# A change to a kernel

A Trainium2 kernel in raw Bass. Each change is traced through the code before it is run; then its result is given, and at the end why.

## The inputs

From the reference program:

~~~python
D_MODEL = 1024
BATCH = 1
SEQ = 2048
DEPTH = 1
PL_DIM = 256
MIX_WIDTH = D_MODEL
DIFF_WIDTH = MIX_WIDTH // 2
RWKV_WIDTH = MIX_WIDTH - DIFF_WIDTH
DIFF_HEAD_DIM = 64
DIFF_HEADS = DIFF_WIDTH // (2 * DIFF_HEAD_DIM)
RWKV_HEAD = 64
RWKV_HEADS = RWKV_WIDTH // RWKV_HEAD
D_DECAY_LORA = 64
D_AAA_LORA = 64
D_GATE_LORA = 160
IN_COLS = 3 * DIFF_WIDTH + 3 * RWKV_WIDTH
ROPE_THETA = 10000.0
Q_BLOCK = 128
NORM_EPS = 1e-6
SUBLN_EPS = 1e-5
GN_EPS = 64e-5
N_GROUPS = 4
EXPERTS_PER_GROUP = 8
N_EXPERTS = N_GROUPS * EXPERTS_PER_GROUP
TOP_K = 2
D_EXPERT = 512
MOE_BLOCK = 128
MAX_POS_OFFSET = 1024
kernel_name = "hymba_diffattn_rwkv7_hmoe_block"
~~~

The reference program's inputs, by name, type and shape:

~~~text
x: float32 [1, 2048, 1024]
p: float32 [1, 1, 2048, 256]
positions: int32 [1, 2048]
attn_norm_g: float32 [1, 1024]
w_in: float32 [1, 1024, 3072]
q_norm_g: float32 [1, 64]
k_norm_g: float32 [1, 64]
lambda_q1: float32 [1, 64]
lambda_k1: float32 [1, 64]
lambda_q2: float32 [1, 64]
lambda_k2: float32 [1, 64]
diff_out_g: float32 [1, 128]
mu_rkv: float32 [1, 3, 512]
mu_wag: float32 [1, 3, 1024]
w0: float32 [1, 512]
w_lora_a: float32 [1, 1024, 64]
w_lora_b: float32 [1, 64, 512]
a0: float32 [1, 512]
a_lora_a: float32 [1, 1024, 64]
a_lora_b: float32 [1, 64, 512]
g_lora_a: float32 [1, 1024, 160]
g_lora_b: float32 [1, 160, 512]
k_k: float32 [1, 512]
k_a: float32 [1, 512]
r_k: float32 [1, 8, 64]
gn_w: float32 [1, 512]
gn_b: float32 [1, 512]
w_out: float32 [1, 1024, 1024]
moe_norm_g: float32 [1, 1024]
w_group: float32 [1, 1024, 4]
w_expert_router: float32 [1, 4, 1024, 8]
w_gate: float32 [1, 32, 1024, 512]
w_up: float32 [1, 32, 1024, 512]
w_down: float32 [1, 32, 512, 1024]
w_pl: float32 [1, 256, 1024]
pl_norm_g: float32 [1, 1024]
pl_gate_norm_g: float32 [1, 1024]
w_pl_gate: float32 [1, 1024, 1024]
~~~

## The kernel

This version passes the check below. Parts that the changes do not touch are left out, as marked.

~~~python
import math
from contextlib import ExitStack, nullcontext
import numpy as np
import concourse.bass as bass
from concourse import mybir
F32 = mybir.dt.float32
I32 = mybir.dt.int32
BF16 = mybir.dt.bfloat16
U32 = mybir.dt.uint32
ALU = mybir.AluOpType
ACT = mybir.ActivationFunctionType
AX = mybir.AxisListType
P = 128
SEQ, D = 2048, 1024
TILES = SEQ // P
KD = D // P
# ... lines 17 to 25 left out
BANK = 512
F32R = mybir.dt.float32r
PARTS = ((0, 0), (0, 1), (1, 0))
# ... lines 29 to 35 left out
    order = []
# ... lines 37 to 58 left out
        sb = lambda n, s, d=F32: ctx.enter_context(nc.sbuf_tensor(n, s, d))
        sems = []
        def sem(name):
            sems.append(t["semctx"].enter_context(nc.semaphore(name)))
            return sems[-1]
# ... lines 64 to 69 left out
        hT = [sb(f"hnT{s}", [P, KD, P + 1]) for s in range(2)]
# ... lines 71 to 87 left out
        turns = by_sin[:, 0:8, :].rearrange("p a b -> p (a b)").rearrange("p (t f) -> p t f", t=TILES)
        ang = by_cos[:, 0:8, :].rearrange("p a b -> p (a b)").rearrange("p (t f) -> p t f", t=TILES)
        half_pi = sb("half_pi", [P, 1])
        pT = ps("p_hT", [P, 2, BANK]); pZ = ps("p_z", [P, BANKS, BANK]); pL = ps("p_l1", [P, BANK]); pLT = ps("p_l1T", [P, BANK])
        x_in = [sem(f"A_x_in{s}") for s in range(2)]
        w_raw = [sem(f"A_w_raw{n}") for n in range(W_PIECES)]
        w_high = sem("A_w_high"); w_low = sem("A_w_low")
# ... lines 95 to 98 left out
        hT_psum = sem("A_hT_psum"); hTa = sem("A_hT_lo"); hTd = sem("A_hT_hi"); h_high = sem("A_h_high"); h_low = sem("A_h_low")
# ... lines 100 to 588 left out
def phase_attention(nc, t, ident, spent=()):
# ... lines 590 to 611 left out
    with ExitStack() as ctx:
        sb = lambda n, s, d=F32: ctx.enter_context(nc.sbuf_tensor(n, s, d))
        sem = lambda n: t["semctx"].enter_context(nc.semaphore(n))
        ps = lambda n, s: ctx.enter_context(nc.psum_tensor(n, s, F32))
# ... lines 616 to 650 left out
            def load(h, a, b):
                n = part(h, a)
                sp.dma_start(kT[:, h, a:b, :], rows_of("kT", h, a, b)).then_inc(k_in[n], 16)
                sp.dma_start(qT[:, h, a:b, :], rows_of("qT", h, a, b)).then_inc(k_in[n], 16)
                sp.dma_start(v[:, h, a:b, :], rows_of("v", h, a, b)).then_inc(v_in[n], 16)
# ... lines 656 to 883 left out
        self.sem, self.at = sem, {n: k + 1 for k, n in enumerate(names)}
# ... lines 885 to 898 left out
PREP_JOBS = ("cum", "pc", "T0", "T1", "T2", "T3")
# ... lines 900 to 906 left out
MAIN_JOBS = [n for n in PE_JOBS if n not in PREP_JOBS]
BANKS = 6
CHUNKS = (slice(0, CK), slice(CK, 2 * CK))
def phase_rwkv(nc, t, ident):
    with ExitStack() as ctx:
        sb = lambda n, s, d=F32: ctx.enter_context(nc.sbuf_tensor(n, s, d))
        sem = lambda n: t["semctx"].enter_context(nc.semaphore(n))
# ... lines 914 to 931 left out
        S = [two(f"c_S{k}", [P, 4, DH]) for k in range(2)]
# ... lines 933 to 936 left out
        ps = ctx.enter_context(nc.psum_tensor("p_ring", [P, 8, BANK], F32))
# ... lines 938 to 947 left out
        def steps(eng, body):
            body(-1, 1, {"prep"}, None)
            body(0, 0, {"main", "prep"}, None)
            with eng.Fori(0, (TILES - 2) // 2) as j:
                body(j * 2 + 1, 1, {"main", "tail", "prep"}, j)
                body(j * 2 + 2, 0, {"main", "tail", "prep"}, j)
            body(TILES - 1, 1, {"main", "tail"}, None)
            body(TILES, 0, {"tail"}, None)
# ... lines 956 to 967 left out
            def load(i, s):
                sp.dma_start(z[s][:], t["zr"][bass.ds(i * P + 1, P), :]).then_inc(z_in[s], 16)
                sp.dma_start(rkv[s][:], t["zr"][bass.ds(i * P, P), :]).then_inc(z_in[s], 16)
                sp.dma_start(sig[s][:], t["lo"][0, bass.ds(i * P, P), :]).then_inc(z_in[s], 16)
                sp.dma_start(a[s][:], t["lo"][1, bass.ds(i * P, P), :]).then_inc(z_in[s], 16)
# ... lines 973 to 977 left out
            def step(i, s, what, j):
                if "tail" in what:
                    sp.wait_ge(PO.sem, PO.value("out", i))
                    sp.dma_start(t["mix"][bass.ds((i - 1) * P, P), RW:2 * RW], yo[:]).then_inc(o_out, 16)
                    if "prep" in what:
                        sp.dma_start(g[1 - s][:], t["lo"][2, bass.ds((i + 1) * P, P), :]).then_inc(g_in[1 - s], 16)
# ... lines 984 to 1060 left out
                    pool.wait_ge(AC.sem, AC.value("P", i))
# ... lines 1062 to 1411 left out
def half(f):
# ... lines 1413 to 1415 left out
GROUPS, PER_GROUP = 4, 8
EXPERTS = GROUPS * PER_GROUP
DX = 512
# ... lines 1419 to 1425 stand in the diff
    body(0, 0)
    body(1, 1)
    with eng.Fori(1, n // 2 - 1) as j:
        body(j * 2, 0)
        body(j * 2 + 1, 1)
    body(n - 2, 0)
# ... lines 1432 to 1440 stand in the diff
    return nc.vector.tensor_tensor(low, src, high, ALU.subtract)
def matmul_split(nc, out, lhsT, rhs, steps, start=True, stop=True):
# ... lines 1443 to 1447 left out
class Rsqrt:
# ... lines 1449 to 1455 left out
    def __call__(self, out, total, i, done):
        pool = self.pool
        if known(i) != 0:
            pool.wait_ge(done, i)
# ... lines 1460 to 1464 left out
def phase_out(nc, t, ident, logits):
    with ExitStack() as ctx:
        sb = lambda n, s, d=F32: ctx.enter_context(nc.sbuf_tensor(n, s, d))
        sem = lambda n: t["semctx"].enter_context(nc.semaphore(n))
# ... lines 1469 to 1472 left out
        h2 = [sb(f"d_h2{s}", [P, D]) for s in range(2)]; x1 = [sb(f"d_x1{s}", [P, D]) for s in range(2)]
        zeros = sb("d_zeros", [P, D]); ss = sb("d_ss", [P, 2]); rstd = sb("d_rstd", [P, 2])
        ps = lambda n, s: ctx.enter_context(nc.psum_tensor(n, s, F32))
        p_mT = ps("pd_mixT", [P, 2, BANK]); p_o = ps("pd_out", [P, 2, BANK]); p_hT = ps("pd_h2T", [P, 2, BANK]); p_l = ps("pd_logits", [P, BANK])
        s_w = [sem(f"D_w_out{h}") for h in range(2)]; w_high = sem("D_w_high"); w_low = sem("D_w_low"); s_par = sem("D_params")
# ... lines 1478 to 1480 left out
        hT_psum = sem("D_h2T_psum"); hT_a = sem("D_h2T_lo"); hT_d = sem("D_h2T_hi"); lg_psum = sem("D_logits_psum"); lg_sb = sem("D_logits")
        passed = sem("D_passed")
# ... lines 1483 to 1525 left out
            def step(i, s):
                pool.wait_ge(ss_done, i + 1)
                pool.sem_inc(passed, 1)
                rsqrt(rstd[:, s:s + 1], ss[:, s:s + 1], i, rstd_done)
            first_pairs_last(pool, TILES, step)
        @block.scalar
        def _(act):
# ... lines 1533 to 1535 left out
            def copy_hT(i):
                act.wait_ge(hT_psum, i + 1)
                nc.scalar.copy(h2T[:, 0:4, :], p_hT[:, 0, :].rearrange("p (k n) -> p k n", k=4)).then_inc(hT_a, 1)
            copy_mT(0, 0)
            for h in range(2):
                half = slice(h * BANK, (h + 1) * BANK)
                act.wait_ge(s_w[h], 16)
                split_high(nc, w2[0][:, :, half], w_sb[:, :, half]).then_inc(w_high, 1)
            def step(i, s):
                if known(i) != TILES - 1:
                    copy_mT(i + 1, 1 - s)
                if known(i) != 0:
                    copy_hT(i - 1)
                act.wait_ge(x1_done, i + 1)
                if known(i) is None or i >= 2:
                    act.wait_ge(h2_out[s], 8 * (i - s))
                    act.wait_ge(hT_psum, i - 1)
                nc.scalar.activation(h2[s][:], x1[s][:], ACT.Square, accum_out=ss[:, s:s + 1]).then_inc(ss_done, 1)
# ... lines 1554 to 1556 left out
        def _(dve):
            def copy_mT(i, s):
                dve.wait_ge(mT_a, i + 1)
                flat = lambda k: mixT[s][k][:].rearrange("p (a k) n -> p a (k n)", a=2)
                split_low(nc, flat(1), p_mT[:], flat(0)).then_inc(mT_d, 1)
            def copy_hT(i):
                dve.wait_ge(hT_psum, i + 1)
                nc.vector.tensor_copy(h2T[:, 4:8, :], p_hT[:, 1, :].rearrange("p (k n) -> p k n", k=4)).then_inc(hT_d, 1)
# ... lines 1565 to 1568 left out
            for h in range(2):
                half = slice(h * BANK, (h + 1) * BANK)
                dve.wait_ge(w_high, h + 1)
                split_low(nc, w2[1][:, :, half], w_sb[:, :, half], w2[0][:, :, half]).then_inc(w_low, 1)
            def step(i, s):
# ... lines 1574 to 1580 left out
                for h in range(2):
                    dve.wait_ge(out_done, i * 2 + (h + 1))
                    half = slice(h * BANK, (h + 1) * BANK)
# ... lines 1584 to 1596 left out
        def _(pe):
# ... lines 1598 to 1618 left out
            def step(i, s):
                pe.wait_ge(mT_a, i + 1)
                pe.wait_ge(mT_d, i + 1)
                for h in range(2):
                    if known(i) != 0:
                        pe.wait_ge(x1_half[h], i)
                    pe.wait_ge(w_low, h + 1)
                    matmul_split(nc, p_o[:, h, :], lambda part, k: mixT[s][part][:, k, :],
                                 lambda part, k: w2[part][:, k, h * BANK:(h + 1) * BANK], KD).then_inc(out_done, 1)
# ... lines 1628 to 1631 left out
                if known(i) != 0:
                    route(i - 1)
# ... lines 1634 to 1640 stand in the diff
        E = EXPERTS
        g8 = sb("r_group_logits", [P, TILES, 8]); gmax = sb("r_group_max", [P, TILES, 8]); gidx = sb("r_group_idx", [P, TILES, 8], U32)
# ... lines 1643 to 1647 left out
        oh = [sb(f"r_onehot{k}", [P, TILES, E]) for k in range(2)]; both = sb("r_both", [P, TILES, E])
        before = sb("r_before", [P, P]); ones = sb("r_ones", [P, P])
# ... lines 1650 to 1657 stand in the diff
        used = sb("r_used", [1, E]); bend1 = sb("r_bend1", [1, E]); turn = sb("r_turn", [1, E])
        order_f = sb("r_order_f", [1, E]); ends_f = sb("r_ends_f", [1, E])
# ... lines 1660 to 1663 left out
        s_oh = sem("R_onehots"); s_rk = sem("R_ranks"); s_ohs = sem("R_row_onehots"); s_ids = sem("R_ids")
# ... lines 1665 to 1674 stand in the diff
            pool.iota(tok_i[:], [[P, TILES]], base=0, channel_multiplier=1)
            pool.memset(ids[:, BLOCKS:BLOCKS + 1], 0)
# ... lines 1677 to 1682 left out
            pool.sem_inc(s_c, 1)
# ... lines 1684 to 1690 left out
        def _(pe):
            pe.wait_ge(s_c, 1)
            pe.wait_ge(s_oh, 1)
            flat = both[:].rearrange("p t e -> p (t e)")
# ... lines 1695 to 1702 left out
        def _(dve):
# ... lines 1704 to 1804 left out
            for q in range(4):
# ... lines 1806 to 1809 left out
                dve.sem_inc(s_ohs, 1)
# ... lines 1811 to 1816 stand in the diff
            dve.drain()
# ... lines 1818 to 1824 left out
            v.tensor_tensor_scan(bend1[:], ones[0:1, 0:E], ends_f[:], 0.0, ALU.mult, ALU.max)
            v.tensor_copy(order[:], order_f[:])
# ... lines 1827 to 1838 stand in the diff
            tt(past[:], past[:], used[:].unsqueeze(1).broadcast_to(sB), ALU.mult)
# ... lines 1840 to 2043 stand in the diff
        pe_in = [sb(f"f_p{s}", [P, PL]) for s in range(2)]; pT = [[sb(f"f_pT{s}{k}", [P, PL // P, P], F32R) for k in range(2)] for s in range(2)]
        x1 = [sb(f"f_x1{s}", [P, D]) for s in range(2)]; x2 = [sb(f"f_x2{s}", [P, D]) for s in range(2)]; hg = sb("f_hg", [P, D]); hgT = [sb(f"f_hgT{k}", [P, KD, P], F32R) for k in range(2)]
        wq2 = [sb(f"f_w_gate{k}", [P, KD, D], F32R) for k in range(2)]; wp2 = [sb(f"f_w_pl{k}", [P, PL // P, D], F32R) for k in range(2)]
        junk = sb("f_junk", [P, D]); junk2 = sb("f_junk2", [P, D], mybir.dt.bfloat16); gate = sb("f_gate", [P, D]); pl = [sb(f"f_pl{s}", [P, D]) for s in range(2)]; out = [sb(f"f_out{s}", [P, D]) for s in range(2)]
        ss = sb("f_ss", [P, 2]); rstd = sb("f_rstd", [P, 2]); pss = sb("f_pl_ss", [P, 2]); prstd = sb("f_pl_rstd", [P, 2])
        ps = lambda n, s: ctx.enter_context(nc.psum_tensor(n, s, F32))
        p_hT = ps("pf_hgT", [P, 2, BANK]); p_g = ps("pf_gate", [P, 2, BANK]); p_pT = ps("pf_pT", [P, BANK]); p_pl = ps("pf_pl", [P, 2, BANK])
        x1_in = [sem(f"F_x1_in{s}") for s in range(2)]; s_wp = sem("F_w_pl"); s_par = [sem(f"F_gain{k}") for k in range(2)]; p_in = [sem(f"F_p_in{s}") for s in range(2)]
        y_in = [sem(f"F_y_in{s}") for s in range(2)]; part = sem("F_x2_part"); x2_done = sem("F_x2"); ss_done = sem("F_ss"); rstd_done = sem("F_rstd"); hg_done = sem("F_hg")
        hT_psum = sem("F_hgT_psum"); hT_a = sem("F_hgT_lo"); hT_d = sem("F_hgT_hi"); pT_psum = sem("F_pT_psum"); pT_a = sem("F_pT_high"); pT_sb = sem("F_pT_low"); w_high = sem("F_w_high"); w_low = sem("F_w_low")
        g_psum = sem("F_gate_psum"); gate_done = sem("F_gate"); pl_psum = sem("F_pl_psum"); pss_done = sem("F_pl_ss"); prstd_done = sem("F_pl_rstd")
        pl_read = sem("F_pl_read"); out_done = sem("F_out_ready"); stored = [sem(f"F_store{s}") for s in range(2)]; idx_ready = sem("F_idx"); passed = sem("F_passed")
        block = ctx.enter_context(nc.Block())
        @block.sync
        def _(sp):
            def load_p(i, s):
                sp.dma_start(pe_in[s][:], t["p"][bass.ds(i * P, P), :]).then_inc(p_in[s], 16)
# ... lines 2061 to 2069 left out
            def step(i, s):
                if known(i) is None or i < TILES - 2:
                    sp.wait_ge(pT_psum, i + 1)
                    load_p(i + 2, s)
                    sp.wait_ge(x2_done, i + 1)
                    load_x1(i + 2, s)
                sp.wait_ge(out_done, i + 1)
                sp.dma_start(t["out"][bass.ds(i * P, P), :], out[s][:]).then_inc(stored[s], 16)
# ... lines 2078 to 2081 left out
        def _(pool):
            rsqrt = Rsqrt(pool, sb, "f_rsqrt", sem("F_rsqrt"))
            rsqrt_pl = Rsqrt(pool, sb, "f_rsqrt_pl", sem("F_rsqrt_pl"))
            def gather(i, s):
                if known(i) is None or i >= 2:
                    pool.wait_ge(x2_done, i - 1)
                pool.sem_inc(passed, 1)
                for k in range(2):
                    pool.tensor_copy(idx[s][k][:], dest[:, k, bass.ds(i, 1)]).then_inc(idx_ready, 1)
                pool.wait_ge(idx_ready, i * 2 + 2)
                pool.sem_inc(passed, 1)
                for k in range(2):
                    pool.indirect_dma_start(y[s][k][:], None, t["y"], bass.IndirectOffsetOnAxis(ap=idx[s][k][:], axis=0)).then_inc(y_in[s], 16)
# ... lines 2095 to 2106 left out
            def step(i, s, more=True):
                if more:
                    gather(i + 2, s)
                if known(i) != TILES - 1:
                    norm(i + 1, 1 - s)
                    norm_pl(i + 1, 1 - s)
# ... lines 2113 to 2118 left out
        def _(act):
# ... lines 2120 to 2123 left out
            def copy_hT(i):
                act.wait_ge(hT_psum, i + 1)
                split_high(nc, hgT[0][:].rearrange("p (a k) n -> p a (k n)", a=2), p_hT[:]).then_inc(hT_a, 1)
            def copy_pT(i, s):
                act.wait_ge(pT_psum, i + 1)
                split_high(nc, pT[s][0][:].rearrange("p k n -> p (k n)"), p_pT[:, 0:PL]).then_inc(pT_a, 1)
# ... lines 2130 to 2135 left out
            copy_pT(1, 1)
            act.wait_ge(s_wp, 16)
# ... lines 2138 to 2144 stand in the diff
            def step(i, s):
                if known(i) != TILES - 1:
                    square(i + 1, 1 - s)
                act.wait_ge(g_psum, i + 1)
                act.wait_ge(out_done, i)
                nc.scalar.activation(gate[:].rearrange("p (a n) -> p a n", a=2), p_g[:], ACT.Sigmoid).then_inc(gate_done, 1)
                if known(i) != TILES - 1:
                    copy_hT(i + 1)
                    if known(i) is None or i < TILES - 2:
                        copy_pT(i + 2, s)
                    square_pl(i + 1, 1 - s)
            first_pairs_last(act, TILES, step)
        @block.vector
        def _(dve):
# ... lines 2159 to 2171 left out
            def copy_hT(i):
                dve.wait_ge(hT_a, i + 1)
                flat = lambda k: hgT[k][:].rearrange("p (a k) n -> p a (k n)", a=2)
                split_low(nc, flat(1), p_hT[:], flat(0)).then_inc(hT_d, 1)
            def copy_pT(i, s):
                dve.wait_ge(pT_a, i + 1)
                flat = lambda k: pT[s][k][:].rearrange("p k n -> p (k n)")
                split_low(nc, flat(1), p_pT[:, 0:PL], flat(0)).then_inc(pT_sb, 1)
# ... lines 2180 to 2193 left out
            dve.wait_ge(w_high, 1)
            split_low(nc, wp2[1][:], wp[:], wp2[0][:]).then_inc(w_low, 1)
# ... lines 2196 to 2202 stand in the diff
            copy_hT(0)
            dve.wait_ge(s_par[1], 16)
            def step(i, s):
                if known(i) != 0:
                    finish(i - 1, 1 - s)
                if known(i) != TILES - 1:
                    combine(i + 1, 1 - s)
                norm_pl(i, s)
                if known(i) != TILES - 1:
                    make_hg(i + 1, 1 - s)
                    copy_hT(i + 1)
                    if known(i) is None or i < TILES - 2:
                        copy_pT(i + 2, s)
# ... lines 2216 to 2256 left out
def block_kernel(nc, a):
    with ExitStack() as ctx:
        sb = lambda n, s, d=F32: ctx.enter_context(nc.sbuf_tensor(n, s, d))
# ... lines 2260 to 2262 left out
        t["semctx"] = ctx
# ... lines 2264 to 2266 left out
        ident = sb("ident", [P, P])
        phase_constants(nc, t, ident)
        with ExitStack() as early:
            t["semctx"] = early
            spent = phase_project(nc, t, ident)
            t["semctx"] = ctx
# ... lines 2273 to 2290 stand in the diff
          "w_pl", "pl_norm_g", "pl_gate_norm_g", "w_pl_gate"]
# ... lines 2292 to 2305 left out
~~~

## The check

Each version is built for the chip and then run in the instruction-level simulator with its race detector on. The run must end, and the outputs must be finite and agree with the reference within bounds. A version can fail by a data race, a semaphore race, a deadlock, NaN or inf, wrong values, a read of memory that it has not written, or a refusal by the build. The simulator fills memory that was never written with NaN and refuses most reads of bytes that still belong to an earlier tile.

## Change 1, to the kernel above

~~~diff
--- before.py
+++ after.py
@@ -1419,7 +1419,10 @@
 KX = DX // P
 BLOCKS = 2 * SEQ // P + EXPERTS
 SLOTS = 3
-PRELOADED = SLOTS - 1
+DOWN_SLOTS = 2
+PRELOADED = 2
+RING = 4
+GRAIN = 2 * DX
 LOW = -3e38
 PL = 256
 def first_pairs_last(eng, n, body):
@@ -1432,9 +1435,12 @@
     body(n - 1, 1)
 def known(i):
     return i if isinstance(i, int) else None
-def load_expert(sp, t, weights, e, s, w_in):
-    for w, name in zip(weights, ("w_gate", "w_up", "w_down")):
-        sp.dma_start(w[:, s], t[name][bass.ds(e, 1)].rearrange("o (k p) n -> p (o k) n", p=P)).then_inc(w_in[s], 16)
+def gu_slot(turn):
+    return (turn + 1) % SLOTS
+def gu_loads(turn):
+    return sum(gu_slot(n) == gu_slot(turn) for n in range(turn + 1))
+def load_matrix(sp, t, dst, name, e, landed):
+    sp.dma_start(dst, t[name][bass.ds(e, 1)].rearrange("o (k p) n -> p (o k) n", p=P)).then_inc(landed, 16)
 def split_high(nc, high, src):
     return nc.scalar.copy(high, src)
 def split_low(nc, low, src, high):
@@ -1634,7 +1640,7 @@
             first_pairs_last(pe, TILES, step)
             h2_transposes(TILES - 1, (TILES - 1) % 2)
             route(TILES - 1)
-def phase_route(nc, t, logits, wts, dest, ids, tab, ends, order, weights, w_in, scratch):
+def phase_route(nc, t, logits, wts, dest, ids, tab, ends, order, wgu, wd, gu_in, dn_in):
     with ExitStack() as ctx:
         sb = lambda n, s, d=F32: ctx.enter_context(nc.sbuf_tensor(n, s, d))
         sem = lambda n: t["semctx"].enter_context(nc.semaphore(n))
@@ -1650,8 +1656,9 @@
         pos = sb("r_pos", [P, TILES, E]); base = sb("r_base", [P, TILES + 1, E])
         nb_i = sb("r_nblocks_i", [P, E], I32); nb = sb("r_nblocks", [P, E]); bend = sb("r_block_end", [P, E]); pstart = sb("r_row_start", [P, E])
         dest_f = sb("r_dest_f", [P, 2, TILES]); lo = sb("r_dest_lo", [P, 2, TILES], U32); hi = sb("r_dest_hi", [P, 2, TILES], U32)
-        lo_f = sb("r_row_f", [P, 2, TILES]); hi_f = sb("r_block_f", [P, 2, TILES]); half = sb("r_half", [1, 4], I32)
+        lo_f = sb("r_row_f", [P, 2, TILES]); hi_f = sb("r_block_f", [P, 2, TILES]); last_turn = sb("r_last_turn", [1, 1])
         tok_i = sb("r_tokens_i", [P, TILES], I32); tok = sb("r_tokens", [P, TILES])
+        scratch = wgu[:, gu_slot(PRELOADED)].rearrange("p a k n -> p (a k n)").rearrange("p (k n) -> p k n", n=D)
         row_oh = scratch[:, 0:4, :].rearrange("p k n -> p (k n)").rearrange("p (a r) -> p a r", r=P)
         block_tok = scratch[:, 4:6, :].rearrange("p k n -> p (k n)").rearrange("p (a b) -> p a b", b=BLOCKS)
         past = scratch[0:1, 6:8, :].rearrange("p k n -> p (k n)").rearrange("p (b e) -> p b e", e=E); be = sb("r_block_expert", [1, BLOCKS]); be_i = sb("r_block_expert_i", [1, BLOCKS], I32)
@@ -1665,10 +1672,13 @@
         block = ctx.enter_context(nc.Block())
         @block.sync
         def _(sp):
-            for s in range(SLOTS):
-                sp.sem_inc(w_in[s], 16)
+            for landed in gu_in + dn_in:
+                sp.sem_inc(landed, 16)
             for e in range(PRELOADED):
-                load_expert(sp, t, weights, e, e, w_in)
+                s = gu_slot(e)
+                load_matrix(sp, t, wgu[:, s, 0], "w_gate", e, gu_in[s])
+                load_matrix(sp, t, wgu[:, s, 1], "w_up", e, gu_in[s])
+                load_matrix(sp, t, wd[:, e], "w_down", e, dn_in[e])
         @block.gpsimd
         def _(pool):
             pool.iota(iota_i[:], [[1, P]], base=0, channel_multiplier=0)
@@ -1811,6 +1821,8 @@
             sR = [1, E, E]
             v.tensor_tensor_scan(turn[:], ones[0:1, 0:E], used[:], 0.0, ALU.mult, ALU.add)
             dve.drain()
+            v.tensor_scalar(last_turn[:], turn[:, E - 1:E], 1.0, None, ALU.subtract)
+            dve.drain()
             tt(turn[:], turn[:], used[:], ALU.subtract)
             dve.drain()
             tt(hit, turn[:].unsqueeze(1).broadcast_to(sR), iota[0:1, 0:E].unsqueeze(2).broadcast_to(sR), ALU.is_equal)
@@ -1827,12 +1839,9 @@
             dve.drain()
             v.tensor_copy(ends[0:1, 0:EXPERTS], bend1[:])
             dve.drain()
-            for s in range(4):
-                v.tensor_scalar(half[:, s:s + 1], ends[0:1, EXPERTS - 1:EXPERTS], (0, -1, 1, 0)[s], None, ALU.add)
-            dve.drain()
-            v.tensor_scalar(half[:], half[:], 1, 4, ALU.arith_shift_right, ALU.logical_shift_left)
-            dve.drain()
-            v.tensor_copy(ends[0:1, EXPERTS:EXPERTS + 4], half[:])
+            v.tensor_scalar(ends[0:1, E:2 * E], ends[0:1, 0:E], 8, 7, ALU.mult, ALU.subtract)
+            v.tensor_scalar(ends[0:1, 3 * E:], ends[0:1, E - 1:E], 2, None, ALU.subtract)
+            v.tensor_scalar(ends[0:1, 2 * E:3 * E], ends[0:1, 0:E], 4, 3, ALU.mult, ALU.subtract)
             sB = [1, BLOCKS, E]
             tt(past[:], bend[0:1, :].unsqueeze(1).broadcast_to(sB), iota[0:1, 0:BLOCKS].unsqueeze(2).broadcast_to(sB), ALU.is_le)
             dve.drain()
@@ -1840,204 +1849,276 @@
             dve.drain()
             v.tensor_reduce(be[:], past[:], AX.X, ALU.add)
             dve.drain()
-            v.tensor_scalar(be[:], be[:], float(E - 1), None, ALU.min)
+            v.tensor_scalar(be[:], be[:], last_turn[0:1, 0:1], None, ALU.min)
             dve.drain()
             v.tensor_copy(be_i[:], be[:])
             dve.drain()
+            n = slice(0, BLOCKS)
             for s in range(SLOTS):
-                v.tensor_scalar(tab[:, 1 + s, :], be_i[:], SLOTS - s, None, ALU.add)
-            v.tensor_scalar(tab[:, 0, :], be_i[:], 43, None, ALU.mult)
-            dve.drain()
-            v.tensor_scalar(tab[:, 1:, :], tab[:, 1:, :], 43, None, ALU.mult)
-            v.tensor_scalar(tab[:, 0, :], tab[:, 0, :], 7, None, ALU.arith_shift_right)
-            dve.drain()
-            v.tensor_scalar(tab[:, 1:, :], tab[:, 1:, :], 7, None, ALU.arith_shift_right)
-            v.scalar_tensor_tensor(tab[:, 0, :], tab[:, 0, :], -SLOTS, be_i[:], ALU.mult, ALU.add)
-            dve.drain()
-            v.tensor_scalar(tab[:, 1:, :], tab[:, 1:, :], 3 * 16, 16, ALU.mult, ALU.add)
+                v.tensor_scalar(tab[:, 1 + s, n], be_i[:], (1, 3, 2)[s], None, ALU.add)
+            v.tensor_scalar(tab[:, 0, n], be_i[:], 1, None, ALU.add)
+            for s in range(DOWN_SLOTS):
+                v.tensor_scalar(tab[:, 2 + SLOTS + s, n], be_i[:], DOWN_SLOTS - s, None, ALU.add)
+            v.tensor_scalar(tab[:, 1 + SLOTS, n], be_i[:], 1, None, ALU.bitwise_and)
+            dve.drain()
+            turns = tab[:, 0:1 + SLOTS, n]; loads = tab[:, 1:1 + SLOTS, n]; loads_dn = tab[:, 2 + SLOTS:, n]
+            v.tensor_copy(be_i[:], tab[:, 0, n])
+            v.tensor_scalar(loads_dn, loads_dn, 1, None, ALU.arith_shift_right)
+            dve.drain()
+            v.tensor_scalar(turns, turns, 43, None, ALU.mult)
+            v.tensor_scalar(loads_dn, loads_dn, 16, 16, ALU.mult, ALU.add)
+            dve.drain()
+            v.tensor_scalar(turns, turns, 7, None, ALU.arith_shift_right)
+            dve.drain()
+            v.scalar_tensor_tensor(tab[:, 0, n], tab[:, 0, n], -SLOTS, be_i[:], ALU.mult, ALU.add)
+            v.tensor_scalar(loads, loads, 32, 16, ALU.mult, ALU.add)
+            dve.drain()
             dve.wait_ge(s_ids, 1)
             v.tensor_copy(ids[:, 0:BLOCKS], ps_i[:, 0:BLOCKS])
             dve.drain()
-def phase_experts(nc, t, ident, ids, tab, ends, order, weights, s_w, w_plg):
+def phase_experts(nc, t, ident, ids, tab, ends, order, wgu, wd, gu_in, dn_in):
     with ExitStack() as ctx:
         sb = lambda n, s, d=F32: ctx.enter_context(nc.sbuf_tensor(n, s, d))
         sem = lambda n: t["semctx"].enter_context(nc.semaphore(n))
-        wg, wu, wd = weights
-        idx = [sb(f"e_idx{s}", [P, 1], U32) for s in range(2)]
-        x = [sb(f"e_x{s}", [P, D]) for s in range(2)]; xT = sb("e_xT", [P, KD, P])
-        sg = sb("e_silu", [P, DX]); h = sb("e_h", [P, DX]); hT = sb("e_hT", [P, KX, P]); y = [sb(f"e_y{s}", [P, D]) for s in range(2)]
+        ring = [sb(f"e_w_part{k}", [P, RING, GRAIN], F32R) for k in range(2)]
+        idx = sb("e_idx", [P, 1], U32); x = sb("e_x", [P, D]); xT = [sb(f"e_xT{k}", [P, KD, P], F32R) for k in range(2)]
+        sg = sb("e_silu", [P, DX]); h = sb("e_h", [P, DX]); hT = [sb(f"e_hT{k}", [P, KX, P], F32R) for k in range(2)]; y = sb("e_y", [P, D])
         ps = lambda n, s: ctx.enter_context(nc.psum_tensor(n, s, F32))
         p_xT = ps("pe_xT", [P, 2, BANK]); p_g = ps("pe_gate", [P, BANK]); p_u = ps("pe_up", [P, BANK])
         p_hT = ps("pe_hT", [P, BANK]); p_y = ps("pe_y", [P, 2, BANK])
-        s_plg = sem("E_w_pl_gate"); ended = sem("E_blocks_ended")
-        x_in = [sem(f"E_x_in{s}") for s in range(2)]; xT_psum = sem("E_xT_psum"); xT_a = sem("E_xT_lo"); xT_d = sem("E_xT_hi")
-        g_done = sem("E_gate"); u_done = sem("E_up"); silu_done = sem("E_silu"); h_done = sem("E_h")
-        hT_psum = sem("E_hT_psum"); hT_sb = sem("E_hT"); y_psum = sem("E_y_psum"); y_half = [sem(f"E_y_half{k}") for k in range(2)]
-        y_out = [sem(f"E_y_store{s}") for s in range(2)]; idx_ready = sem("E_idx"); passed = sem("E_passed"); passed_pe = sem("E_passed_pe"); passed_sp = sem("E_passed_sp")
+        idx_ready = sem("E_idx"); x_in = sem("E_x_in"); xT_psum = sem("E_xT_psum"); xT_high = sem("E_xT_high"); xT_low = sem("E_xT_low")
+        gu_high = sem("E_gate_up_high"); gu_low = sem("E_gate_up_low"); gu_used = sem("E_gate_up_used")
+        dn_high = sem("E_down_high"); dn_low = sem("E_down_low"); dn_used = sem("E_down_used")
+        silu_done = sem("E_silu"); h_done = sem("E_h"); hT_psum = sem("E_hT_psum"); hT_high = sem("E_hT_high"); hT_low = sem("E_hT_low")
+        y_done = sem("E_y"); y_out = sem("E_y_store"); s_plg = sem("E_w_pl_gate")
+        passed = sem("E_passed"); passed_sp = sem("E_passed_sp"); passed_act = sem("E_passed_act")
         block = ctx.enter_context(nc.Block())
+        gate_grain = lambda slot, g: wgu[:, bass.ds(slot, 1), g // 4, (g % 4) * 2:(g % 4) * 2 + 2, :].rearrange("p o k n -> p (o k n)")
+        down_grain = lambda slot, g: wd[:, bass.ds(slot, 1), g, :].rearrange("p o n -> p (o n)")
         @block.sync
         def _(sp):
-            def load(turn, s, before):
-                e = sp.value_load(order[0:1, bass.ds(turn, 1)], min_val=0, max_val=EXPERTS - 1)
-                if known(turn) is None or turn >= SLOTS:
-                    blocks = sp.value_load(ends[0:1, bass.ds(turn - SLOTS, 1)], min_val=1, max_val=BLOCKS)
-                    sp.wait_ge(s_w[s], before * (3 * 16) + 16)
+            for turn in range(PRELOADED, EXPERTS):
+                s, n = gu_slot(turn), turn // SLOTS
+                e = sp.value_load(order[0:1, turn:turn + 1], min_val=0, max_val=EXPERTS - 1)
+                if turn >= SLOTS:
+                    a = EXPERTS + turn - SLOTS
+                    grains = sp.value_load(ends[0:1, a:a + 1], min_val=1, max_val=8 * BLOCKS + 1)
+                    sp.wait_ge(gu_in[s], gu_loads(turn - SLOTS) * 32 + 16)
+                    sp.wait_ge(gu_low, grains)
                     sp.sem_inc(passed_sp, 1)
-                    sp.wait_ge(ended, blocks)
-                    sp.sem_inc(passed_sp, 1)
-                load_expert(sp, t, weights, e, s, s_w)
-            for turn in range(PRELOADED, SLOTS):
-                load(turn, turn, 0)
-            with sp.Fori(1, EXPERTS // SLOTS) as j:
-                for s in range(SLOTS):
-                    load(j * SLOTS + s, s, j)
-            for turn in range(EXPERTS // SLOTS * SLOTS, EXPERTS):
-                load(turn, turn % SLOTS, EXPERTS // SLOTS)
-            sp.dma_start(w_plg[:], t["w_pl_gate"].rearrange("(k p) n -> p k n", p=P)).then_inc(s_plg, 16)
-            for s in range(SLOTS):
-                sp.wait_ge(s_w[s], 3 * 16 * len(range(s, EXPERTS, SLOTS)) + 16)
-            sp.wait_ge(s_plg, 16)
-        def steps(eng, body):
+                load_matrix(sp, t, wgu[:, s, 0], "w_gate", e, gu_in[s])
+                load_matrix(sp, t, wgu[:, s, 1], "w_up", e, gu_in[s])
+                a = 2 * EXPERTS + turn - DOWN_SLOTS
+                grains = sp.value_load(ends[0:1, a:a + 1], min_val=1, max_val=4 * BLOCKS + 1)
+                sp.wait_ge(dn_in[turn % DOWN_SLOTS], turn // DOWN_SLOTS * 16 + 16)
+                sp.wait_ge(dn_low, grains)
+                sp.sem_inc(passed_sp, 1)
+                load_matrix(sp, t, wd[:, turn % DOWN_SLOTS], "w_down", e, dn_in[turn % DOWN_SLOTS])
+            last = 2 * EXPERTS - SLOTS
+            grains = sp.value_load(ends[0:1, last:last + 1], min_val=1, max_val=8 * BLOCKS + 1)
+            sp.wait_ge(gu_in[0], gu_loads(EXPERTS - SLOTS) * 32 + 16)
+            sp.wait_ge(gu_low, grains)
+            sp.sem_inc(passed_sp, 1)
+            for half in range(2):
+                sp.dma_start(wgu[:, 0, half], t["w_pl_gate"][:, half * BANK:(half + 1) * BANK].rearrange("(k p) n -> p k n", p=P)).then_inc(s_plg, 16)
+            for s in range(1, SLOTS):
+                sp.wait_ge(gu_in[s], gu_loads(EXPERTS - SLOTS + s) * 32 + 16)
+            for s in range(DOWN_SLOTS):
+                sp.wait_ge(dn_in[s], EXPERTS // DOWN_SLOTS * 16 + 16)
+            sp.wait_ge(s_plg, 32)
+        def steps(eng, body, tail):
             last = eng.value_load(ends[0:1, EXPERTS - 1:EXPERTS], min_val=BLOCKS // 2 + 1, max_val=BLOCKS)
             for i in range(4):
-                body(i, i % 2, nullcontext)
+                body(i)
             with eng.Fori(2, BLOCKS // 4) as j:
-                body(j * 2, 0, nullcontext)
-                body(j * 2 + 1, 1, nullcontext)
+                for s in range(2):
+                    body(j * 2 + s)
             with eng.Fori(BLOCKS // 4, BLOCKS // 2) as j:
                 for s in range(2):
-                    with eng.If(last > j * 2 + s):
-                        body(j * 2 + s, s, lambda: eng.If(last > j * 2 + (s + 1)))
+                    with eng.If(last > j * 2 + (s + 1)):
+                        body(j * 2 + s)
+            tail(eng.value_load(ends[0:1, 3 * EXPERTS:], min_val=BLOCKS // 2 - 1, max_val=BLOCKS - 2))
         @block.gpsimd
         def _(pool):
-            def gather(i, s):
-                if known(i) is None or i >= 2:
-                    pool.wait_ge(xT_psum, i - 1)
-                pool.sem_inc(passed, 1)
-                pool.tensor_copy(idx[s][:], ids[:, bass.ds(i, 1)]).then_inc(idx_ready, 1)
+            def gather(i):
+                if known(i) != 0:
+                    pool.wait_ge(xT_psum, i)
+                    pool.sem_inc(passed, 1)
+                pool.tensor_copy(idx[:], ids[:, bass.ds(i, 1)]).then_inc(idx_ready, 1)
                 pool.wait_ge(idx_ready, i + 1)
                 pool.sem_inc(passed, 1)
-                pool.indirect_dma_start(x[s][:], None, t["h2"], bass.IndirectOffsetOnAxis(ap=idx[s][:], axis=0)).then_inc(x_in[s], 16)
-            gather(0, 0)
-            def step(i, s, fresh):
-                with fresh():
-                    gather(i + 1, 1 - s)
-            steps(pool, step)
-            counts = [pool.value_load(ends[0:1, EXPERTS + k:EXPERTS + k + 1], min_val=16, max_val=8 * BLOCKS + 16) for k in range(4)]
-            for s in range(2):
-                pool.wait_ge(y_out[s], counts[s])
+                pool.indirect_dma_start(x[:], None, t["h2"], bass.IndirectOffsetOnAxis(ap=idx[:], axis=0)).then_inc(x_in, 16)
+            def tail(i):
+                pool.wait_ge(y_out, i * 16 + 16)
                 pool.sem_inc(passed, 1)
-                pool.wait_ge(x_in[s], counts[2 + s])
+                pool.wait_ge(x_in, i * 16 + 32)
                 pool.sem_inc(passed, 1)
-        def store_free(eng, i, s):
-            if known(i) is None or i >= 2:
-                eng.wait_ge(y_out[s], 8 * (i - s))
+            gather(0)
+            steps(pool, lambda i: gather(i + 1), tail)
         @block.scalar
         def _(act):
             def copy_xT(i):
                 act.wait_ge(xT_psum, i + 1)
-                nc.scalar.copy(xT[:, 0:4, :], p_xT[:, 0, :].rearrange("p (k n) -> p k n", k=4)).then_inc(xT_a, 1)
+                if known(i) != 0:
+                    act.wait_ge(gu_used, i * 8)
+                split_high(nc, xT[0][:].rearrange("p (a k) n -> p a (k n)", a=2), p_xT[:]).then_inc(xT_high, 1)
+            def copy_hT(i):
+                act.wait_ge(hT_psum, i + 1)
+                if known(i) != 0:
+                    act.wait_ge(dn_used, i * 4)
+                split_high(nc, hT[0][:].rearrange("p k n -> p (k n)"), p_hT[:]).then_inc(hT_high, 1)
+            def loaded(i, loads, row):
+                for s, landed in enumerate(loads):
+                    count = act.value_load(tab[0:1, row + s, bass.ds(i, 1)], min_val=16, max_val=32 * EXPERTS)
+                    act.wait_ge(landed, count)
+                    act.sem_inc(passed_act, 1)
+            def gate(i):
+                loaded(i, gu_in, 1)
+                slot = act.value_load(tab[0:1, 0, bass.ds(i, 1)], min_val=0, max_val=SLOTS - 1)
+                for g in range(4):
+                    if known(i) is None or i >= 2:
+                        act.wait_ge(dn_used, i * 4 + (g - 7))
+                    elif i == 1:
+                        act.wait_ge(gu_used, 4 + g + 1)
+                    split_high(nc, ring[0][:, g, :], gate_grain(slot, g)).then_inc(gu_high, 1)
+            def up(i):
+                slot = act.value_load(tab[0:1, 0, bass.ds(i, 1)], min_val=0, max_val=SLOTS - 1)
+                for g in range(4):
+                    act.wait_ge(gu_used, i * 8 + (g + 1))
+                    split_high(nc, ring[0][:, g, :], gate_grain(slot, 4 + g)).then_inc(gu_high, 1)
+            def down(i, before):
+                loaded(i, dn_in, 1 + SLOTS + 1)
+                slot = act.value_load(tab[0:1, 1 + SLOTS, bass.ds(i, 1)], min_val=0, max_val=DOWN_SLOTS - 1)
+                for g in range(4):
+                    before(g)
+                    split_high(nc, ring[0][:, g, :], down_grain(slot, g)).then_inc(dn_high, 1)
+            def store_y(i):
+                act.wait_ge(dn_used, i * 4 + 4)
+                if known(i) != 0:
+                    act.wait_ge(y_out, i * 16)
+                nc.scalar.copy(y[:].rearrange("p (a n) -> p a n", a=2), p_y[:]).then_inc(y_done, 1)
+                act.wait_ge(y_done, i + 1)
+                act.dma_start(t["y"][bass.ds(i * P, P), :], y[:]).then_inc(y_out, 16)
+            def body(i):
+                if known(i) != 0:
+                    copy_hT(i - 1)
+                up(i)
+                act.wait_ge(gu_used, i * 8 + 4)
+                if known(i) != 0:
+                    act.wait_ge(h_done, i)
+                nc.scalar.activation(sg[:], p_g[:], ACT.Silu).then_inc(silu_done, 1)
+                if known(i) != 0:
+                    down(i - 1, lambda g: act.wait_ge(gu_used, i * 8 + (5 + g)))
+                copy_xT(i + 1)
+                gate(i + 1)
+                if known(i) != 0:
+                    store_y(i - 1)
+            def tail(i):
+                copy_hT(i)
+                down(i, lambda g: act.wait_ge(gu_low, i * 8 + (g + 10)))
+                store_y(i)
             copy_xT(0)
-            def step(i, s, fresh):
-                with fresh():
-                    act.wait_ge(g_done, i + 1)
-                    act.wait_ge(h_done, i)
-                    nc.scalar.activation(sg[:], p_g[:], ACT.Silu).then_inc(silu_done, 1)
-                    copy_xT(i + 1)
-                if known(i) != 0:
-                    copy_y(i - 1, 1 - s)
-                    for k in range(2):
-                        act.wait_ge(y_half[k], i)
-                    act.dma_start(t["y"][bass.ds((i - 1) * P, P), :], y[1 - s][:]).then_inc(y_out[1 - s], 16)
-            def copy_y(i, s):
-                act.wait_ge(y_psum, i + 1)
-                store_free(act, i, s)
-                nc.scalar.copy(y[s][:, 0:BANK], p_y[:, 0, :]).then_inc(y_half[0], 1)
-            steps(act, step)
+            gate(0)
+            steps(act, body, tail)
         @block.vector
         def _(dve):
             def copy_xT(i):
-                dve.wait_ge(xT_psum, i + 1)
-                nc.vector.tensor_copy(xT[:, 4:8, :], p_xT[:, 1, :].rearrange("p (k n) -> p k n", k=4)).then_inc(xT_d, 1)
+                dve.wait_ge(xT_high, i + 1)
+                flat = lambda k: xT[k][:].rearrange("p (a k) n -> p a (k n)", a=2)
+                split_low(nc, flat(1), p_xT[:], flat(0)).then_inc(xT_low, 1)
             def copy_hT(i):
-                dve.wait_ge(hT_psum, i + 1)
-                nc.vector.tensor_copy(hT[:], p_hT[:].rearrange("p (k n) -> p k n", k=KX)).then_inc(hT_sb, 1)
-            def copy_y(i, s):
-                dve.wait_ge(y_psum, i + 1)
-                dve.sem_inc(ended, 1)
-                store_free(dve, i, s)
-                nc.vector.tensor_copy(y[s][:, BANK:D], p_y[:, 1, :]).then_inc(y_half[1], 1)
-            dve.sem_inc(ended, 1)
-            copy_xT(0)
-            def step(i, s, fresh):
+                dve.wait_ge(hT_high, i + 1)
+                flat = lambda k: hT[k][:].rearrange("p k n -> p (k n)")
+                split_low(nc, flat(1), p_hT[:], flat(0)).then_inc(hT_low, 1)
+            def gate_up(i, first):
+                slot = dve.value_load(tab[0:1, 0, bass.ds(i, 1)], min_val=0, max_val=SLOTS - 1)
+                for g in range(first, first + 4):
+                    dve.wait_ge(gu_high, i * 8 + (g + 1))
+                    split_low(nc, ring[1][:, g % 4, :], gate_grain(slot, g), ring[0][:, g % 4, :]).then_inc(gu_low, 1)
+            def down(i):
+                slot = dve.value_load(tab[0:1, 1 + SLOTS, bass.ds(i, 1)], min_val=0, max_val=DOWN_SLOTS - 1)
+                for g in range(4):
+                    dve.wait_ge(dn_high, i * 4 + (g + 1))
+                    split_low(nc, ring[1][:, g, :], down_grain(slot, g), ring[0][:, g, :]).then_inc(dn_low, 1)
+            def body(i):
                 if known(i) != 0:
                     copy_hT(i - 1)
-                with fresh():
-                    dve.wait_ge(silu_done, i + 1)
-                    dve.wait_ge(u_done, i + 1)
+                gate_up(i, 4)
+                if known(i) != 0:
+                    down(i - 1)
+                dve.wait_ge(silu_done, i + 1)
+                dve.wait_ge(gu_used, i * 8 + 8)
+                if known(i) != 0:
                     dve.wait_ge(hT_psum, i)
-                    nc.vector.tensor_tensor(h[:], sg[:], p_u[:], ALU.mult).then_inc(h_done, 1)
-                    copy_xT(i + 1)
-                if known(i) != 0:
-                    copy_y(i - 1, 1 - s)
-            steps(dve, step)
+                nc.vector.tensor_tensor(h[:], sg[:], p_u[:], ALU.mult).then_inc(h_done, 1)
+                copy_xT(i + 1)
+                gate_up(i + 1, 0)
+            def tail(i):
+                copy_hT(i)
+                down(i)
+            dve.sem_inc(gu_low, 1)
+            dve.sem_inc(dn_low, 1)
+            copy_xT(0)
+            gate_up(0, 0)
+            steps(dve, body, tail)
         @block.tensor
         def _(pe):
-            def x_transposes(i, s):
-                pe.wait_ge(x_in[s], 8 * (i + 2 - s))
-                pe.wait_ge(xT_a, i)
-                pe.wait_ge(xT_d, i)
+            def x_transposes(i):
+                pe.wait_ge(x_in, i * 16 + 16)
+                if known(i) != 0:
+                    pe.wait_ge(xT_low, i)
                 for k in range(KD):
-                    last = nc.tensor.transpose(p_xT[:, k // 4, (k % 4) * P:(k % 4 + 1) * P], x[s][:, k * P:(k + 1) * P], ident[:])
+                    last = nc.tensor.transpose(p_xT[:, k // 4, (k % 4) * P:(k % 4 + 1) * P], x[:, k * P:(k + 1) * P], ident[:])
                 last.then_inc(xT_psum, 1)
             def h_transposes(i):
                 pe.wait_ge(h_done, i + 1)
-                pe.wait_ge(hT_sb, i)
+                if known(i) != 0:
+                    pe.wait_ge(hT_low, i)
                 for k in range(KX):
                     last = nc.tensor.transpose(p_hT[:, k * P:(k + 1) * P], h[:, k * P:(k + 1) * P], ident[:])
                 last.then_inc(hT_psum, 1)
-            def slot_of(i):
-                return pe.value_load(tab[0:1, 0, bass.ds(i, 1)], min_val=0, max_val=SLOTS - 1)
-            def gate_up(i, s):
-                slot = slot_of(i)
-                loads = [pe.value_load(tab[0:1, 1 + k, bass.ds(i, 1)], min_val=16, max_val=48 * EXPERTS) for k in range(SLOTS)]
-                for k in range(SLOTS):
-                    pe.wait_ge(s_w[k], loads[k])
-                    pe.sem_inc(passed_pe, 1)
-                pe.wait_ge(xT_a, i + 1)
-                pe.wait_ge(xT_d, i + 1)
-                pe.wait_ge(silu_done, i)
-                for w, bank, done in ((wg, p_g, g_done), (wu, p_u, u_done)):
-                    if done is u_done:
+            def gate_up(i):
+                pe.wait_ge(xT_low, i + 1)
+                if known(i) != 0:
+                    pe.wait_ge(silu_done, i)
+                for g in range(8):
+                    if g == 4 and known(i) != 0:
                         pe.wait_ge(h_done, i)
-                    for k in range(KD):
-                        last = nc.tensor.matmul(bank[:], xT[:, k, :], w[:, bass.ds(slot, 1), k, :].rearrange("p o n -> p (o n)"),
-                                                start=(k == 0), stop=(k == KD - 1))
-                    last.then_inc(done, 1)
+                    pe.wait_ge(gu_low, i * 8 + (g + 2))
+                    bank = (p_g, p_u)[g // 4]
+                    for k in range(2):
+                        for a, b in PARTS:
+                            first, final = g % 4 == 0 and k == 0 and (a, b) == PARTS[0], g % 4 == 3 and k == 1 and (a, b) == PARTS[-1]
+                            last = nc.tensor.matmul(bank[:], xT[a][:, g % 4 * 2 + k, :], ring[b][:, g % 4, k * DX:(k + 1) * DX], start=first, stop=final)
+                    last.then_inc(gu_used, 1)
             def down(i):
-                slot = slot_of(i)
-                pe.wait_ge(hT_sb, i + 1)
-                for half in range(2):
-                    pe.wait_ge(y_half[half], i)
-                    for k in range(KX):
-                        last = nc.tensor.matmul(p_y[:, half, :], hT[:, k, :],
-                                                wd[:, bass.ds(slot, 1), k, half * BANK:(half + 1) * BANK].rearrange("p o n -> p (o n)"),
-                                                start=(k == 0), stop=(k == KX - 1))
-                last.then_inc(y_psum, 1)
-            x_transposes(0, 0)
-            def step(i, s, fresh):
+                pe.wait_ge(hT_low, i + 1)
+                if known(i) != 0:
+                    pe.wait_ge(y_done, i)
+                for g in range(4):
+                    pe.wait_ge(dn_low, i * 4 + (g + 2))
+                    for half in range(2):
+                        for a, b in PARTS:
+                            first, final = g == 0 and (a, b) == PARTS[0], g == 3 and (a, b) == PARTS[-1]
+                            last = nc.tensor.matmul(p_y[:, half, :], hT[a][:, g, :], ring[b][:, g, half * BANK:(half + 1) * BANK], start=first, stop=final)
+                    last.then_inc(dn_used, 1)
+            def body(i):
                 if known(i) != 0:
                     h_transposes(i - 1)
-                with fresh():
-                    gate_up(i, s)
-                    x_transposes(i + 1, 1 - s)
+                gate_up(i)
+                x_transposes(i + 1)
                 if known(i) != 0:
                     down(i - 1)
-            steps(pe, step)
-def phase_final(nc, t, ident, wq, wts, dest):
+            def tail(i):
+                h_transposes(i)
+                down(i)
+            x_transposes(0)
+            steps(pe, body, tail)
+def phase_final(nc, t, ident, wts, dest):
     with ExitStack() as ctx:
         sb = lambda n, s, d=F32: ctx.enter_context(nc.sbuf_tensor(n, s, d))
         sem = lambda n: t["semctx"].enter_context(nc.semaphore(n))
+        wq = sb("w_pl_gate_sb", [P, 2, KD, BANK])
         wp = sb("f_w_pl", [P, PL // P, D]); g_gain = sb("f_gate_gain", [P, D]); p_gain = sb("f_pl_gain", [P, D])
         idx = [[sb(f"f_idx{s}{k}", [P, 1], U32) for k in range(2)] for s in range(2)]
         y = [[sb(f"f_y{s}{k}", [P, D]) for k in range(2)] for s in range(2)]
@@ -2138,7 +2219,7 @@
             split_high(nc, wp2[0][:], wp[:]).then_inc(w_high, 1)
             for h in range(2):
                 half = slice(h * BANK, (h + 1) * BANK)
-                split_high(nc, wq2[0][:, :, half], wq[:, :, half]).then_inc(w_high, 1)
+                split_high(nc, wq2[0][:, :, half], wq[:, h]).then_inc(w_high, 1)
             square_pl(0, 0)
             square(0, 0)
             copy_hT(0)
@@ -2196,7 +2277,7 @@
             for h in range(2):
                 half = slice(h * BANK, (h + 1) * BANK)
                 dve.wait_ge(w_high, h + 2)
-                split_low(nc, wq2[1][:, :, half], wq[:, :, half], wq2[0][:, :, half]).then_inc(w_low, 1)
+                split_low(nc, wq2[1][:, :, half], wq[:, h], wq2[0][:, :, half]).then_inc(w_low, 1)
             combine(0, 0)
             dve.wait_ge(s_par[0], 16)
             make_hg(0, 0)
@@ -2273,18 +2354,18 @@
             phase_attention(nc, t, ident, spent)
         phase_rwkv(nc, t, ident)
         wts = sb("expert_weights", [P, TILES, 2]); dest = sb("expert_rows", [P, 2, TILES], U32)
-        ids = sb("row_tokens", [P, BLOCKS + 1], U32); tab = sb("block_table", [1, 1 + SLOTS, BLOCKS], I32); ends = sb("turn_ends", [1, EXPERTS + 4], I32)
+        ids = sb("row_tokens", [P, BLOCKS + 1], U32); tab = sb("block_table", [1, 2 + SLOTS + DOWN_SLOTS, BLOCKS + 2], I32); ends = sb("turn_ends", [1, 3 * EXPERTS + 1], I32)
         order = sb("turn_experts", [1, EXPERTS], I32)
-        w_in = [ctx.enter_context(nc.semaphore(f"E_weights_in{s}")) for s in range(SLOTS)]
-        w_plg = sb("w_pl_gate_sb", [P, KD, D])
+        gu_in = [ctx.enter_context(nc.semaphore(f"E_gate_up_in{s}")) for s in range(SLOTS)]
+        dn_in = [ctx.enter_context(nc.semaphore(f"E_down_in{s}")) for s in range(DOWN_SLOTS)]
         with ExitStack() as moe:
-            msb = lambda n, s, d=F32: moe.enter_context(nc.sbuf_tensor(n, s, d))
-            logits = msb("router_logits", [P, TILES, GROUPS + EXPERTS])
-            phase_out(nc, t, ident, logits)
-            weights = [msb("w_gate_sb", [P, SLOTS, KD, DX]), msb("w_up_sb", [P, SLOTS, KD, DX]), msb("w_down_sb", [P, SLOTS, KX, D])]
-            phase_route(nc, t, logits, wts, dest, ids, tab, ends, order, weights, w_in, w_plg)
-            phase_experts(nc, t, ident, ids, tab, ends, order, weights, w_in, w_plg)
-        phase_final(nc, t, ident, w_plg, wts, dest)
+            with nc.sbuf_tensor("router_logits", [P, TILES, GROUPS + EXPERTS], F32, side="right") as logits:
+                phase_out(nc, t, ident, logits)
+                wgu = moe.enter_context(nc.sbuf_tensor("w_gate_up_sb", [P, SLOTS, 2, KD, DX], F32))
+                wd = moe.enter_context(nc.sbuf_tensor("w_down_sb", [P, DOWN_SLOTS, KX, D], F32))
+                phase_route(nc, t, logits, wts, dest, ids, tab, ends, order, wgu, wd, gu_in, dn_in)
+            phase_experts(nc, t, ident, ids, tab, ends, order, wgu, wd, gu_in, dn_in)
+        phase_final(nc, t, ident, wts, dest)
 INPUTS = ["x", "p", "positions", "attn_norm_g", "w_in", "q_norm_g", "k_norm_g", "lambda_q1", "lambda_k1", "lambda_q2", "lambda_k2",
           "diff_out_g", "mu_rkv", "mu_wag", "w0", "w_lora_a", "w_lora_b", "a0", "a_lora_a", "a_lora_b", "g_lora_a", "g_lora_b",
           "k_k", "k_a", "r_k", "gn_w", "gn_b", "w_out", "moe_norm_g", "w_group", "w_expert_router", "w_gate", "w_up", "w_down",
~~~

### Trace

1. Hunks in order.
- Constants: `DOWN_SLOTS = 2`, `PRELOADED = 2`, `RING = 4`, `GRAIN = 1024`.
- Helpers `gu_slot`, `gu_loads`, `load_matrix` replace `load_expert`.
- `phase_route`: new signature; `last_turn`; `scratch` is now `wgu` slot `gu_slot(2)`; preloads on `gu_in`, `dn_in`.
- `ends` gains rows `8*end-7`, `4*end-3` and the scalar `last-2`; `be` clamped by `last_turn`; `tab` rebuilt with 7 rows.
- `phase_experts`: float32r `ring`, `xT`, `hT`; single `x`, `y`, `idx`; new semaphores; `steps` with `tail`; `w_pl_gate` loaded into `wgu[:, 0, half]`.
- `phase_final`: allocates `wq = sb("w_pl_gate_sb", [P, 2, KD, BANK])` and reads `wq[:, h]`.
- `block_kernel`: `tab` widened to `BLOCKS + 2`, `ends` to 97, `logits` with `side="right"`, `w_plg` removed.

2. Slots. `gu_slot` gives 1, 2, 0, 1 for turns 0 to 3, and `gu_slot(29) = 0`, `gu_slot(30) = 1`, `gu_slot(31) = 2`. `scratch` is slot 0, which the preloads (slots 1, 2) do not touch. Its size is 2·8·512 = 8192 elements, so `n=D` gives 8 rows, the shape of the old scratch. Turn 2 writes slot 0 only in the next block.

3. Table arithmetic. Row 0 is `(be+1) mod 3` through `*43 >> 7`; for 32, 1376>>7 = 10 and 32−30 = 2, equal to `gu_slot(31)`. Load counts: slot 0 is `(be+1)//3`, slot 1 `(be+3)//3`, slot 2 `(be+2)//3`. At be=0 these are 0, 1, 0; at be=2 they are 1, 1, 1; both agree with the load order. Down counts `(be+2)>>1` and `(be+1)>>1` give 1, 0 at be=0 and 1, 1 at be=1. The factors `32, 16` and `16, 16` match two DMAs and one DMA per load plus the opening `sem_inc(landed, 16)`. Drains stand between the dependent steps. The counts hold.

4. Block range. Is a `tab` column of 64 or more read? The body runs only when `last > i + 1`, so `gate(i + 1)` reads column at most `last − 1 ≤ 63`. Unconditional bodies cover i = 0..31 and read column 32, inside `0:BLOCKS`. `ends[E-1]` counts blocks plus one: the old `ended` semaphore started at 1 and `min_val=BLOCKS // 2 + 1`. So `tail` receives `last − 2`, the last body index. With last = 40, bodies run to i = 38, `tail(38)` runs, and block 39 is a dummy whose gate half alone is split. The two extra columns stay unread.

5. ACT ring reuse. ACT order is gate(0), up(0), gate(1), up(1), down(0), gate(2). PE order is gate_up(0), gate_up(1), down(0), gate_up(2).
- `up(i)` grain g waits `gu_used >= i*8+g+1`, the gate grain in that ring slot.
- `gate(1)` waits `4+g+1`, the up(0) grain.
- `down(i-1)` waits `i*8+5+g`, the up(i) grain.
- `gate(2)` waits `dn_used >= 8+g-7 = g+1`, the down(0) grain.
- In the tail the ring holds the dummy gate(i+1), never read by PE; the wait is `gu_low >= i*8+g+10 = 1+(i+1)*8+g+1`, the DVE low of that grain.
Each overwrite is closed by its own wait.

6. Cycles? In ACT `body(i)`, `copy_xT(i + 1)` needs `xT_psum >= i+2`, which PE gives after `gate_up(i)` and before `down(i-1)`. `gate(i + 1)` needs `dn_used` from PE `down(i-1)`, which needs `y_done >= i-1` from `store_y(i-2)` in the previous ACT body and `dn_low` from DVE `down(i-1)`, placed before the multiply. DVE `down(i-1)` needs ACT `down(i-1)`, after the Silu, which needs `h_done >= i` from the previous DVE body. On SP, turn t waits `gu_low >= 8*ends[t-3]-7`; with `ends = blocks+1` this is `8*blocks+1`, all lows of those blocks. The down wait is `4*blocks+1` for turn t−2. ACT `gate(i+1)` for turn t needs both gu loads of turn t, issued after the down wait of turn t−1, which needs down of turn t−3, a block at most i−2 and already done. No cycle forms. The lines that make `ends_f` are left out.

7. Single buffers. `gather(i)` waits `xT_psum >= i`, after the transposes that read `x`, which also follow the gather DMA that read `idx`. `store_y(i)` waits `y_out >= i*16` before rewriting `y`. `p_y` is rewritten after `y_done >= i`. `p_xT` and `p_hT` are read by ACT, then by DVE behind `xT_high` and `hT_high`. The down accumulation interleaves two halves in two separate banks, and the Trainium skill, "PSUM — Partial Sum Buffer", states that a first matmul clears the bits of its own bank only. The banks total 2+1+1+1+2 = 7 of 8. These orders are all carried by waits.

8. Space in `phase_experts`, per partition: `wgu` 98304, `wd` 32768, `ring` 2×16384 = 32768, `x` 4096, `xT` 8192, `sg` 2048, `h` 2048, `hT` 4096, `y` 4096, `idx` 4: 188420 bytes. Persistent tensors add `ident` 512, `wts` 128, `dest` 128, `ids` 260, `tab` 1848, `ends` 388, `order` 128, about 3.4 KiB; further persistent lines are left out. About 188 KiB lies well under the roughly 208 KiB that the Trainium skill, "SBUF — State Buffer", gives as usable.

9. The new name `wq`. Who writes `w_pl_gate_sb` before its first read? The old code passed in `w_plg`, filled by `sp.dma_start(w_plg[:], t["w_pl_gate"]...)`. The new DMA is `sp.dma_start(wgu[:, 0, half], t["w_pl_gate"][:, half * BANK:...])`, whose destination is `w_gate_up_sb`. That tensor is released when `moe` closes, before `phase_final`. `wq` is then the first allocation in `phase_final`, 2·8·512·4 = 32768 bytes, the size and layout of `wgu[:, 0]`. `logits` moved to the right side, so `wgu` was the first left allocation after the persistent tensors, and `wq` most likely lands on the same address. The code relies on the bytes surviving under a new tensor.
The name `wq` is new, so every write to it would stand in the diff; the diff holds only two uses, both reads: `split_high(nc, wq2[0][:, :, half], wq[:, h])` on ACT and `split_low(nc, wq2[1][:, :, half], wq[:, h], ...)` on DVE. The old `wq` was only read in this phase, with the same `wq[:, :, half]` form. No DMA or engine instruction writes `w_pl_gate_sb`. The first read, on ACT at h = 0, therefore takes bytes last written under `w_gate_up_sb`. The simulator refuses most reads of bytes that still belong to an earlier tile; if the address differed, the bytes would belong to another earlier tensor just the same.

10. Operand legality. The float32r tensors are written by `split_high` and `split_low` and read by matmuls in pairs of float32r operands; `ring` is addressed statically, while the register-held `slot` now sits on ACT and DVE SBUF reads of 4-byte elements. The integer `tensor_scalar` pair `ALU.mult, ALU.subtract` joins two arithmetic operations. For `side="right"` and for the release order of `logits` the Trainium skill does not say; right and left allocations are separate in the code's intent.

11. Weighing. Routing tables, ring reuse, semaphore counts and space close on printed lines. A build refusal over register use by the unrolled `value_load` calls on SP or over `side="right"` is possible but follows from no printed line. The read of `wq` in step 9 happens on every schedule, at the start of `phase_final`, with no write under that name. The forecast is a refused read of memory that still holds another tile's data.

Verdict before the run: it reads memory that it has not written, or goes out of bounds (chance of passing: 14 in 100).

### Result

The version read memory that it had not written, or went out of bounds.

~~~text
RuntimeError: Attempt to read data for sbuf tensor w_pl_gate_sb (id: 256) accessed memory that's potentially conflicting with
  - w_gate_up_sb (line 2364, 
~~~

## Trying a fix

Step 9 found it: `w_pl_gate_sb` is `wq`, never written, and the conflicting `w_gate_up_sb` is `wgu`; the message is cut after line 2364. A live extra tensor overfills `phase_experts`, so the load moves to `phase_final`, into `wq`, with a semaphore that ACT awaits.

~~~diff
--- before.py
+++ after.py
@@ -1891,5 +1891,5 @@
         dn_high = sem("E_down_high"); dn_low = sem("E_down_low"); dn_used = sem("E_down_used")
         silu_done = sem("E_silu"); h_done = sem("E_h"); hT_psum = sem("E_hT_psum"); hT_high = sem("E_hT_high"); hT_low = sem("E_hT_low")
-        y_done = sem("E_y"); y_out = sem("E_y_store"); s_plg = sem("E_w_pl_gate")
+        y_done = sem("E_y"); y_out = sem("E_y_store")
         passed = sem("E_passed"); passed_sp = sem("E_passed_sp"); passed_act = sem("E_passed_act")
         block = ctx.enter_context(nc.Block())
@@ -1915,16 +1915,8 @@
                 sp.sem_inc(passed_sp, 1)
                 load_matrix(sp, t, wd[:, turn % DOWN_SLOTS], "w_down", e, dn_in[turn % DOWN_SLOTS])
-            last = 2 * EXPERTS - SLOTS
-            grains = sp.value_load(ends[0:1, last:last + 1], min_val=1, max_val=8 * BLOCKS + 1)
-            sp.wait_ge(gu_in[0], gu_loads(EXPERTS - SLOTS) * 32 + 16)
-            sp.wait_ge(gu_low, grains)
-            sp.sem_inc(passed_sp, 1)
-            for half in range(2):
-                sp.dma_start(wgu[:, 0, half], t["w_pl_gate"][:, half * BANK:(half + 1) * BANK].rearrange("(k p) n -> p k n", p=P)).then_inc(s_plg, 16)
-            for s in range(1, SLOTS):
+            for s in range(SLOTS):
                 sp.wait_ge(gu_in[s], gu_loads(EXPERTS - SLOTS + s) * 32 + 16)
             for s in range(DOWN_SLOTS):
                 sp.wait_ge(dn_in[s], EXPERTS // DOWN_SLOTS * 16 + 16)
-            sp.wait_ge(s_plg, 32)
         def steps(eng, body, tail):
             last = eng.value_load(ends[0:1, EXPERTS - 1:EXPERTS], min_val=BLOCKS // 2 + 1, max_val=BLOCKS)
@@ -2119,5 +2111,5 @@
         sb = lambda n, s, d=F32: ctx.enter_context(nc.sbuf_tensor(n, s, d))
         sem = lambda n: t["semctx"].enter_context(nc.semaphore(n))
-        wq = sb("w_pl_gate_sb", [P, 2, KD, BANK])
+        wq = sb("w_pl_gate_sb", [P, 2, KD, BANK]); s_wq = sem("F_w_gate")
         wp = sb("f_w_pl", [P, PL // P, D]); g_gain = sb("f_gate_gain", [P, D]); p_gain = sb("f_pl_gain", [P, D])
         idx = [[sb(f"f_idx{s}{k}", [P, 1], U32) for k in range(2)] for s in range(2)]
@@ -2138,4 +2130,6 @@
         @block.sync
         def _(sp):
+            for h in range(2):
+                sp.dma_start(wq[:, h], t["w_pl_gate"][:, h * BANK:(h + 1) * BANK].rearrange("(k p) n -> p k n", p=P)).then_inc(s_wq, 16)
             def load_p(i, s):
                 sp.dma_start(pe_in[s][:], t["p"][bass.ds(i * P, P), :]).then_inc(p_in[s], 16)
@@ -2218,4 +2212,5 @@
             act.wait_ge(s_wp, 16)
             split_high(nc, wp2[0][:], wp[:]).then_inc(w_high, 1)
+            act.wait_ge(s_wq, 32)
             for h in range(2):
                 half = slice(h * BANK, (h + 1) * BANK)
~~~

Two DMAs now fill both halves of `wq`, and ACT waits for the full 32 before its first read; DVE follows through `w_high`. No tensor is added and one semaphore replaces another. SP still awaits all `gu_in` totals in the experts block, now slot 0 as well. The risk left is a later fault in `phase_final` or wrong values from the new expert path, which the refused read would have hidden. Chance of passing: 85 in 100.

The patched version passed the check.

The run confirms that `wq`, loaded in `phase_final`, passes; the patched version was not run on a chip. The patch cures the fault: the reads stand behind a DMA into the same tensor. It gives up loading `w_pl_gate` into the free slot during the experts block, and so any overlap with the last expert turns. The failing version already awaited the total of `gu_in[0]`, before its load into slot 0; the patch only moves that wait into the loop. The hunks passed together and none was tested alone.

## Why change 1 failed

The rule is the check's: bytes written under a released tensor do not count as written for a new tensor at the same address, and the simulator refuses most reads of such bytes, so here the reader's own tensor needs a write before its first read. The kernel before the change was protected because the DMA wrote `w_plg` and `phase_final` read that same tensor. On a chip (not run) the failing version would read correct data if `wq` fell exactly on slot 0, which the message does not show.

The trace in hindsight. Step 9 decided it. Step 9 is false in one point: the name `wq` is not new, since the old `phase_final(nc, t, ident, wq, wts, dest)` already took it as a parameter. Only the allocation is new, so the diff alone could not exclude a write in left-out lines; the message and the pass of the patched version bear the step's reading out. Its guess of the same address is confirmed only as an overlap.

The persistent tensors listed in step 8 add to 3392 bytes, which is 3.3 KiB rather than 3.4. The sum of 188420 bytes recounts, and the two together make 191812 bytes, or 187.3 KiB. Step 4 inferred the plus one in `ends` from the old `ended` semaphore and `min_val`, and step 6 rested on the unprinted `ends_f` lines, so step 11 goes too far in saying that the tables and counts close on printed lines; the patched version keeps that arithmetic.

The doubts of steps 10 and 11 over `side="right"` and the registers of SP's `value_load` calls are settled: the build accepted both, and the patched version keeps `side="right"` and all of those calls but the last. The trace named no second fault, and the run of the patched version showed none.

To carry over. When a change gives a later phase a newly allocated SBUF tensor in place of a passed-in one, find the instruction that writes it under that name before its first read. Bytes left at that address by a released tensor do not count as written for the simulator.
